# A change to a kernel

A Trainium2 kernel in raw Bass. Each change is traced through the code before it is run; then its result is given, and at the end why.

## The inputs

From the reference program:

~~~python
D_MODEL = 1024
BATCH = 1
SEQ = 512
DEPTH = 1
DEC_BATCH = 1
DEC_SEQ = 32
PAST_LEN = 256
CHUNK = 64
EPS = 1e-6
MLA_HEADS = 8
Q_LORA = 256
KV_LORA = 128
NOPE_DIM = 64
ROPE_DIM = 32
V_DIM = 64
ROPE_THETA = 10000.0
QBLK = 128
GLA_HEADS = 4
GLA_DK = 128
GLA_DV = 256
GATE_RANK = 16
GATE_TEMP = 16.0
GLA_BLOCK = 16
N_GROUPS = 4
EXPERTS_PER_GROUP = 8
N_EXPERTS = 32
TOP_K = 2
EXPERT_FF = 512
ROUTE_BLOCK = 128
IN_SPLITS = (Q_LORA, KV_LORA, ROPE_DIM, GLA_HEADS * GLA_DK, GLA_HEADS * GLA_DK, GLA_HEADS * GLA_DV, GATE_RANK, GLA_HEADS * GLA_DV, D_MODEL, D_MODEL)
IN_COLS = Q_LORA + KV_LORA + ROPE_DIM + 2 * GLA_HEADS * GLA_DK + 2 * GLA_HEADS * GLA_DV + GATE_RANK + 2 * D_MODEL
kernel_name = "streaming_mla_gla_hier_moe"
~~~

The reference program's inputs, by name, type and shape:

~~~text
x_prompt: float32 [1, 512, 1024]
x_sample: float32 [1, 32, 1024]
cache_ckv: float32 [1, 1, 256, 128]
cache_krope: float32 [1, 1, 256, 32]
state_gla: float32 [1, 1, 4, 128, 256]
w_in: float32 [1, 1024, 5552]
g_norm_mix: float32 [1, 1024]
g_qnorm: float32 [1, 256]
w_uq: float32 [1, 256, 768]
g_kvnorm: float32 [1, 128]
w_ukv: float32 [1, 128, 1024]
w_gate2: float32 [1, 16, 512]
b_gate2: float32 [1, 512]
g_gla_norm: float32 [1, 256]
w_branch_a: float32 [1, 512, 1024]
w_branch_b: float32 [1, 1024, 1024]
w_out: float32 [1, 1024, 1024]
g_norm_ffn: float32 [1, 1024]
w_router_group: float32 [1, 1024, 4]
b_router_group: float32 [1, 4]
w_router_expert: float32 [1, 1024, 32]
b_router_expert: float32 [1, 32]
w_exp_gate: float32 [1, 32, 1024, 512]
w_exp_up: float32 [1, 32, 1024, 512]
w_exp_down: float32 [1, 32, 512, 1024]
g_norm_final: float32 [1024]
~~~

## The kernel

This version passes the check below. Parts that the changes do not touch are left out, as marked.

~~~python
from contextlib import ExitStack
import numpy as np
import concourse.bass as bass
from concourse import mybir
ALU = mybir.AluOpType
ACT = mybir.ActivationFunctionType
AX = mybir.AxisListType
F32 = mybir.dt.float32
F32R = mybir.dt.float32r
BF16 = mybir.dt.bfloat16
U32 = mybir.dt.uint32
I32 = mybir.dt.int32
P = 128
D = 1024
SEQ, DEC, PAST = 512, 32, 256
TOK = SEQ + DEC
HALF = TOK // 2
NT = 5
ROWS = [P, P, P, P, DEC]
KD = D // P
EPS = 1e-6
HEADS, Q_LORA, KV_LORA, NOPE, ROPE, VD = 8, 256, 128, 64, 32, 64
QK = NOPE + ROPE
ATT_SCALE = float(1.0 / np.sqrt(QK))
GH, DK, DV, RANK = 4, 128, 256, 16
# ... lines 26 to 30 left out
NBLK = NE + NOVER
# ... lines 32 to 44 left out
CONST_AT = {}
# ... lines 46 to 52 left out
def shape_constants():
    c = np.zeros((P, NCONST), np.float32)
    def put(name, a):
        at, n = CONST_AT[name]
        c[:, at:at + n] = a
# ... lines 58 to 85 left out
EARLY_GR = 4
# ... lines 87 to 89 left out
def weight_tiles():
    t = [("cq", 0), ("cq", 1), ("kv", 0), ("kr", 0)] + [("gr", j) for j in range(EARLY_GR)] + [("uq", 0), ("uq", 1)]
    t += [("gq", j) for j in range(4)] + [("gk", j) for j in range(4)] + [("gv", j) for j in range(8)]
    t += [("gr", j) for j in range(EARLY_GR, 8)]
    for j in (0, 1):
        t += [("ga", j), ("wa", j)]
    for j in (0, 1):
        t += [("gb", j), ("wb", j)]
    for j in range(2, 8):
        t += [("ga", j), ("wa", j), ("gb", j), ("wb", j)]
    t += [("wo", j) for j in range(8)]
# ... lines 101 to 107 stand in the diff
    for n, (k, j) in enumerate(WT):
        if (k == "gr" and j >= EARLY_GR) or (k, j) in (("ga", 0), ("wa", 0)):
            continue
# ... lines 111 to 113 left out
        if (k, j) == ("gv", 7):
            for c in range(NT):
                if c < 4:
                    o.append(("gr", EARLY_GR + c, WT_INDEX["gr", EARLY_GR + c]))
                o += [("og", c, None), ("st", c, None)]
            o += [("ga", 0, WT_INDEX["ga", 0]), ("om", 0, None), ("om", 1, None), ("wa", 0, WT_INDEX["wa", 0]),
# ... lines 120 to 123 left out
LAST_OUT = {}
for _o, (_k, _j, _w) in enumerate(OUT):
    if _w is not None:
        LAST_OUT[_w] = _o
def n_loads(w):
    return {"kr": 4, "uq": 6}.get(w[0], 1)
# ... lines 130 to 134 left out
def split_columns(n):
    return 4 * P if WT[n][0] == "wa" else D
class Steps:
    def __init__(self, eng, sem):
        self.eng, self.sem, self.n = eng, sem, 0
    def __call__(self, ins):
        ins.then_inc(self.sem, 1)
        self.n += 1
    def settle(self):
# ... lines 144 to 155 stand in the diff
        _build(nc, t, ctx)
def _build(nc, t, ctx):
    def sem(name):
# ... lines 159 to 161 left out
    BASE = 16512
    class Region:
        def __init__(self, at):
            self.at = at
        def __call__(self, name, shape, dt=F32, after=None):
            n = 1
            for s in shape[1:]:
                n *= s
            size = n * mybir.dt.size(dt)
            h = nc.alloc_sbuf_tensor_at(name, shape, dt, offset=self.at)
            self.at += (size + 31) // 32 * 32
            return h
    R = Region(BASE)
    X = R("x_rows", [P, NT, D])
    cst = R("cst", [P, NCONST])
    mean256 = R("mean256", [P, P])
    mean128 = R("mean128", [P, P])
    ones = R("ones", [P, P])
    eps_col = R("eps_col", [P, 1])
    qlow = R("qlow", [1, P], BF16)
    khigh = R("khigh", [1, P], BF16)
    g_mix = R("g_mix", [P, KD])
    g_q = R("g_q", [P, 2])
    g_kv = R("g_kv", [P, 1])
    g_gla = R("g_gla", [P, 2])
    g_ffn = R("g_ffn", [P, KD])
    g_fin = R("g_fin", [P, D])
    w_rt = R("w_rt", [P, KD, 64])
    b_rt = R("b_rt", [P, GROUPS + NE])
    w_g2 = R("w_g2", [RANK + 1, GH * DK])
    st_x = R("st_x", [P, 6, NT])
    meta = R("meta", [1, NOVER + 1], I32)
    G1 = R("gather_at", [P, NBLK])
    S1 = R("scatter_at", [P, NBLK])
    gidx = R("gidx", [P, 1], U32)
    sidx = [R(f"sidx{n}", [P, 1], U32) for n in range(2)]
# ... lines 198 to 213 stand in the diff
    glr = A("glr", [RANK + 1, TOK])
    AFTER_OA = A.at
# ... lines 216 to 221 stand in the diff
    kcat = [A(f"kcat{n}", [P, 2, KEYS]) for n in range(2)]
    rtmp = A("rtmp", [P, 2, TOK])
    caches = A("caches", [P, 2, 2, P])
    obuf = A("obuf", [P, NT, KV_LORA])
    kbuf = A("kbuf", [P, NT, ROPE])
    SM = A.at
    cqn_hi = A("cqn_hi", [P, 2, TOK], F32R)
    cqn_lo = A("cqn_lo", [P, 2, TOK], F32R)
    kr = A("kr", [P, TOK])
    kvr = A("kvr", [P, TOK])
    kvs = A("kvs", [P, TOK])
    rk = A("rk", [P, TOK])
    assert A.at <= LAST - 4096, A.at
    Q_ = Region(KC)
    cq = Q_("cq", [P, 2, TOK])
    cqs = Q_("cqs", [P, 2, TOK])
    rq = Q_("rq", [P, TOK])
    S_ = Region(SM)
# ... lines 240 to 245 stand in the diff
    AFTER_OG = G.at
    gvT = [G(f"gvT{n}", [P, TOK]) for n in range(2)]
    vtok = G("vtok", [P, NT, GH * DV])
    la = G("la", [P, NT, GH * DK])
    GS = G.at
# ... lines 251 to 257 left out
    assert G.at <= LAST - 4096, G.at
    S_smp = nc.alloc_sbuf_tensor_at("S_smp", [P, GH, DV], F32, offset=LAST - 4096)
    grs = nc.alloc_sbuf_tensor_at("grs", [P, 8, TOK], F32, offset=BASE)
    G2 = Region(GS)
    lmin = G2("lmin", [P, NT, GH * DK])
    N_ = Region(AFTER_OG)
    ob_lo = nc.alloc_sbuf_tensor_at("ob_lo", [P, 8, TOK], F32R, offset=OG)
    ob_hi = N_("ob_hi", [P, 8, TOK], F32R)
# ... lines 266 to 269 left out
    MG0 = N_.at
    assert N_.at <= GS
    ors = [nc.alloc_sbuf_tensor_at(f"ors{n}", [P, TOK], F32, offset=at) for n, at in enumerate((BASE + 8 * TOK * 4, AFTER_OA - TOK * 4))]
# ... lines 273 to 275 left out
    E_ = Region(YT)
# ... lines 277 to 279 left out
    msum1 = nc.alloc_sbuf_tensor_at("msum1", [P, TOK], F32, offset=E_.at - TOK * 4)
    F_ = Region(MG)
    h2 = F_("h2", [P, NT, D])
    lgT = F_("lgT", [64, TOK])
    K_ = Region(RING)
    xsb = K_("xsb", [P, D])
    xsT = K_("xsT", [P, KD, P])
# ... lines 287 to 289 left out
    W_ = Region(K_.at)
# ... lines 291 to 309 left out
    def con(name, rows=P):
        at, n = CONST_AT[name]
        return cst[0:rows, at:at + n]
    proj = ctx.enter_context(nc.psum_tensor("proj", [P, 2, 2, 512], F32))
    bank = ctx.enter_context(nc.psum_tensor("bank", [P, 4, 512], F32))
# ... lines 315 to 324 left out
    w_loaded = [sem(f"w_loaded{n}") for n in range(NRAW)]
# ... lines 326 to 337 left out
    x_rms = sem("x_rms")
    xn_ready = sem("xn_ready")
    xT_ready = sem("xT_ready")
    hTf_ready = sem("hTf_ready")
    hT_hi_ready = sem("hT_hi_ready")
    hT_ready = sem("hT_ready")
    w_high = sem("w_high")
    w_split = sem("w_split")
    proj_done = sem("proj_done")
# ... lines 347 to 387 left out
    ob_high = sem("ob_high")
    ob_ready = sem("ob_ready")
    mg_ready = sem("mg_ready")
# ... lines 391 to 436 left out
    const_loaded = sem("const_loaded")
# ... lines 438 to 479 left out
    def _(sp):
        def weight_source(n):
            kind, j = WT[n]
            dst = raw[n % NRAW]
            if kind == "kr":
                d3 = dst[:, :].rearrange("p (k c) -> p k c", k=KD)
                src = w_in.rearrange("(k p) c -> p k c", p=P)
                lr, k0 = COLS["lr"], COLS["kr"]
                return [(d3[:, :, 0:64], src[:, :, lr:lr + 64]), (d3[:, :, 64:96], src[:, :, k0:k0 + 32]),
                        (d3[:, :, 96:112], src[:, :, k0 + 16:k0 + 32]), (d3[:, :, 112:128], src[:, :, k0:k0 + 16])]
            if kind == "uq":
                d4 = dst[:, :].rearrange("p (k h c) -> p k h c", k=2, h=4)
                src = w_uq.rearrange("(k p) (h c) -> p k h c", p=P, c=QK)
                return [p for k in range(2) for p in (
                    (d4[:, k, :, 0:96], src[:, k, 4 * j:4 * j + 4, :]),
                    (d4[:, k, :, 96:112], src[:, k, 4 * j:4 * j + 4, 80:96]),
                    (d4[:, k, :, 112:128], src[:, k, 4 * j:4 * j + 4, 64:80]))]
            w = {"wa": w_a, "wb": w_b, "wo": w_o}.get(kind, w_in)
            k = {"wa": 4}.get(kind, KD)
            c0 = COLS.get(kind, 0) + j * P
            return [(dst[:, 0:k * P].rearrange("p (k c) -> p k c", k=k),
                     w.rearrange("(k p) c -> p k c", p=P)[:, :, c0:c0 + P])]
        def load_weights(n):
            if n >= NRAW:
                sp.wait_ge(w_split, n - NRAW + 1)
            for dst, src in weight_source(n):
                sp.dma_start(dst, src).then_inc(w_loaded[n % NRAW], 16)
        for i in range(NT):
            sp.dma_start(X[0:ROWS[i], i, :], x_src(i)).then_inc(x_loaded[i], 16)
            if i == 0:
                sp.dma_start(cst[:, :], t["shape_constants"]).then_inc(const_loaded, 16)
                sp.dma_start(g_mix[:, :], t["g_mix_cols"]).then_inc(const_loaded, 16)
                sp.dma_start(g_q[:, :], t["g_q_cols"]).then_inc(const_loaded, 16)
                sp.dma_start(g_kv[:, :], t["g_kv_cols"]).then_inc(const_loaded, 16)
                sp.dma_start(g_gla[:, :], t["g_gla_cols"]).then_inc(const_loaded, 16)
                sp.dma_start(g_ffn[:, :], t["g_ffn_cols"]).then_inc(const_loaded, 16)
        for n in range(NRAW):
# ... lines 517 to 524 left out
        sp.dma_start(g_fin[:, :], t["g_norm_final"].rearrange("(a d) -> a d", a=1).to_broadcast([P, D])).then_inc(sides_loaded, 16)
# ... lines 526 to 529 left out
        for n in range(NRAW, len(WT)):
            load_weights(n)
            if n == WT_INDEX["gq", 2]:
                sp.wait_ge(out_copied, 1)
                sp.dma_start(t["ckv_prompt"].rearrange("a b (c p) d -> p (a b c) d", p=P), obuf[:, 0:4, :]).then_inc(lat_stored, 16)
                sp.dma_start(t["ckv_sample"].rearrange("a b p d -> (a b p) d"), obuf[0:DEC, 4, :]).then_inc(lat_stored, 16)
                sp.dma_start(t["krope_prompt"].rearrange("a b (c p) d -> p (a b c) d", p=P), kbuf[:, 0:4, :]).then_inc(lat_stored, 16)
                sp.dma_start(t["krope_sample"].rearrange("a b p d -> (a b p) d"), kbuf[0:DEC, 4, :]).then_inc(lat_stored, 16)
            if n == WT_INDEX["gv", 5]:
                sp.dma_start(S_smp[:, :, :], t["state_gla"].rearrange("a b h p v -> p (a b h) v")).then_inc(state_loaded, 16)
            if n == WT_INDEX["wa", 0]:
                sp.wait_ge(S_ready, 4)
                sp.dma_start(t["gla_prompt"].rearrange("a b h p v -> p (a b h) v"), S_st[:, :, :]).then_inc(S_stored, 16)
                sp.wait_ge(S_ready, 5)
                sp.dma_start(t["gla_sample"].rearrange("a b h p v -> p (a b h) v"), S_smp[:, :, :]).then_inc(S_stored, 16)
            if n == WT_INDEX["gb", 1]:
                sp.wait_ge(ob_ready, GH)
                for i in range(NT):
                    sp.dma_start(X[0:ROWS[i], i, :], x_src(i)).then_inc(x_loaded[i], 16)
        def load_expert(s, part, e):
            w = (w_eg, w_eu, w_ed)[part]
            k = (KD, KD, 4)[part]
            src = w[e:e + 1] if isinstance(e, int) else w[bass.ds(e, 1)]
            sp.dma_start(we[s][part][:, :].rearrange("p (k f) -> p k f", k=k),
                         src.rearrange("o p k f -> (o p) k f")).then_inc(we_loaded[s][part], 16)
        sp.wait_ge(proj_done, OUT_INDEX["wb", 7] + 1)
        sp.wait_ge(mg_ready, 8)
        for s, part in ((0, 0), (0, 1), (0, 2), (1, 0), (1, 1)):
            load_expert(s, part, s)
        sp.wait_ge(proj_done, OUT_INDEX["wo", 7] + 1)
        load_expert(2, 0, 2)
        for i in range(NT):
            sp.wait_ge(h2_ready, i + 1)
            sp.dma_start(rows[i * P:i * P + ROWS[i], :], h2[0:ROWS[i], i, :]).then_inc(rows_stored, 16)
# ... lines 564 to 584 left out
        with sp.If(n_more > 0):
            with sp.Fori(0, NOVER) as b:
                with sp.If(b < n_more):
                    e = sp.value_load(meta[0:1, bass.ds(b, 1)], min_val=0, max_val=NE - 1)
                    sp.wait_ge(more_free, b + 1)
                    for part in range(3):
                        w = (w_eg, w_eu, w_ed)[part]
                        sp.dma_start(we[0][part][:, :].rearrange("p (k f) -> p k f", k=(KD, KD, 4)[part]),
# ... lines 593 to 595 left out
        for i in range(NT):
            sp.dma_start(zc[i][0:ROWS[i], :, :].rearrange("p c d -> p (c d)"), pair_rows[i * P:i * P + ROWS[i], :])\
                .then_inc(combined_loaded[i], 16)
        for i in range(NT):
            sp.wait_ge(y_ready, i + 1)
            dst = flat("y_prompt")[i * P:(i + 1) * P, :] if i < 4 else flat("y_sample")
            sp.dma_start(dst, zo[i][0:ROWS[i], :]).then_inc(y_stored, 16)
        sp.wait_ge(y_stored, 16 * NT)
        sp.wait_ge(S_stored, 32)
        sp.wait_ge(lat_stored, 64)
    @block.gpsimd
    def _(pool):
# ... lines 608 to 629 stand in the diff
        def gather(n, done):
            pool.indirect_dma_start(out=xsb[0:n, :], out_offset=None, in_=rows[:, :],
                                    in_offset=bass.IndirectOffsetOnAxis(ap=gidx[0:n, 0:1], axis=0),
# ... lines 633 to 667 left out
        for i in range(NT):
            r = ROWS[i]
# ... lines 670 to 672 left out
    def _(pe):
        ident = con("ident")
        emitted = [0]
        def take(kind, j):
            o = emitted[0]
            assert OUT[o][:2] == (kind, j), (OUT[o], kind, j)
# ... lines 679 to 682 left out
        def add_x(slot, j):
            for i in range(NT):
                r = ROWS[i]
                for half in range(2):
                    a, b = max(i * P, half * HALF), min(i * P + r, (half + 1) * HALF)
                    if a < b:
                        pe.matmul(proj[:, slot, half, a - half * HALF:b - half * HALF], X[0:r, i, j * P:(j + 1) * P],
                                  ident[0:r, a - i * P:b - i * P], start=False, stop=False)
# ... lines 691 to 702 stand in the diff
                                   start=(m == 0), stop=(m == len(terms) - 1))
                if kind == "wo" and m == 0:
                    add_x(slot, j)
            mm.then_inc(proj_done, 1)
        pe.wait_ge(const_loaded, 96)
        for i in range(NT):
            r = ROWS[i]
            pe.wait_ge(xn_ready, i + 1)
            if i >= 2:
                pe.wait_ge(hTf_ready, i - 1)
            for k in range(KD):
                at = (k % 4) * P
                mm = pe.transpose(bank[:, 2 * (i % 2) + k // 4, at:at + r], xn[i % 2][0:r, k * P:(k + 1) * P], ident[0:r, 0:r])
            mm.then_inc(xT_ready, 1)
        pe.wait_ge(hT_ready, NT)
        product("cq", 0)
        product("cq", 1)
        product("kv", 0)
        product("kr", 0)
        product("gr", 0)
        pe.wait_ge(consts_set, 1)
        pe.wait_ge(hTf_ready, NT)
# ... lines 725 to 736 left out
        product("gr", 1)
        pe.wait_ge(caches_loaded, 32)
        pe.wait_ge(lat_rms, 2)
# ... lines 740 to 745 stand in the diff
        pe.transpose(bank[0:DEC, 2, 0:P], ckvA[:, SEQ + PAST:KEYS], ident)
        pe.wait_ge(kpe_ready, 1)
# ... lines 748 to 754 stand in the diff
            product("uq", h)
        pe.wait_ge(kv_loaded, 32)
        pe.wait_ge(keys_ready, 1)
        for b in range(7):
            o, slot = take("V", b)
            r = P if b < 6 else DEC
            pe.matmul(proj[0:r, slot, 0, :], ckvA[:, b * P:b * P + r], w_kv[:, FF:2 * FF], start=True, stop=True)\
                .then_inc(proj_done, 1)
        def keys(hp):
# ... lines 764 to 767 left out
            mm.then_inc(proj_done, 1)
# ... lines 769 to 823 left out
        for j in range(4):
            product("gq", j)
        for j in range(4):
            product("gk", j)
        pe.wait_ge(sides_loaded, 112)
        pe.wait_ge(oa_done, 20)
        for c in range(NT):
            L = ROWS[c]
# ... lines 832 to 838 left out
        def decays(c):
            L = ROWS[c]
            if c == 0:
                pe.wait_ge(la_ready, 2)
            else:
                pe.wait_ge(bS_ready, c)
            for h in range(GH):
                mm = pe.matmul(bank[:, cum_bank(c), h * P:h * P + L], la[0:L, c, h * DK:(h + 1) * DK], con("tri16")[0:L, 0:L],
                               start=True, stop=True)
            mm.then_inc(cum_done, 1)
# ... lines 849 to 858 left out
        for j in range(8):
            product("gv", j)
            if j >= 1:
                turn_values(j - 1)
            if j == EARLY_CUM:
                pe.wait_ge(vtok_ready, j - 1)
                decays(0)
        turn_values(7)
        pe.wait_ge(vtok_ready, 8)
        for c in range(NT):
            L = ROWS[c]
            exK, exQ2, exKd, exQ1, _ = chunk_views(L, c)
            pe.wait_ge(kq_ready, c + 1)
            if c >= 1:
                pe.wait_ge(att_masked, c)
                pe.wait_ge(kdT_copied, c)
            for h in range(GH):
                for s in range(L // SUB):
                    mm = pe.matmul(bank[32 * s:32 * s + 32, 1, h * P:h * P + L], exQ2[:, h, s, :], exK[:, h, s, :],
                                   start=True, stop=True)
            mm.then_inc(att_done, 1)
            for h in range(GH):
                mm = pe.transpose(bank[0:L, 3, h * P:(h + 1) * P], exKd[:, h, :], ident)
            mm.then_inc(kdT_done, 1)
            if c + 1 < NT:
                decays(c + 1)
            if c < 4:
                product("gr", EARLY_GR + c)
            pe.wait_ge(att_masked, c + 1)
            if c >= 1:
                pe.wait_ge(attT_copied, c)
            for h in range(GH):
                mm = pe.transpose(bank[0:L, 2, h * P:h * P + L], att[0:L, h, 0:L], ident[0:L, 0:L])
            mm.then_inc(attT_done, 1)
            o, slot = take("og", c)
            pe.wait_ge(attT_copied, c + 1)
            state = None
            if c == 4:
                pe.wait_ge(state_loaded, 16)
# ... lines 898 to 901 left out
            for n in range(8):
                h = n // 2
                out = proj[:, slot, n // 4, (n % 4) * P:(n % 4) * P + L]
                mm = pe.matmul(out, vtok[0:L, c, n * P:(n + 1) * P], attT[0:L, h, 0:L], start=True, stop=state is None)
                if state is not None:
                    mm = pe.matmul(out, state[:, h, (n % 2) * P:(n % 2 + 1) * P], exQ1[:, h, :], start=False, stop=True)
            mm.then_inc(proj_done, 1)
# ... lines 909 to 913 left out
            mm.then_inc(proj_done, 1)
        def o_mean(h):
# ... lines 916 to 921 left out
            mm.then_inc(proj_done, 1)
        product("ga", 0)
        o_mean(0)
        o_mean(1)
        product("wa", 0)
        o_mean(2)
        o_mean(3)
# ... lines 929 to 942 stand in the diff
        def logits(j):
            pe.wait_ge(x2T_read, j + 1)
            for half in range(2):
                mm = pe.matmul(bank[0:64, 2 + half, 0:HALF], w_rt[:, j, :], yT[:, j, half * HALF:(half + 1) * HALF],
                               start=(j == 0), stop=(j == KD - 1))
            if j == KD - 1:
                mm.then_inc(logits_done, 1)
        for j in range(8):
            product("wo", j)
# ... lines 952 to 954 left out
        def x2_rows(i):
            r = ROWS[i]
# ... lines 957 to 969 left out
        for i in range(NT):
            r = ROWS[i]
# ... lines 972 to 981 left out
        at = bank[:, 3, 0:NBLK]
        for n in range(2 * NT):
            pe.matmul(at, lanes[:, n, :], q_p[:, n, :], start=(n == 0), stop=False)
            mm = pe.matmul(at, lanes[:, n, :], q_i[:, n, :], start=False, stop=(n == 2 * NT - 1))
# ... lines 986 to 1003 left out
        def down(s, wd, done):
            for k in range(4):
                pe.matmul(proj[0:SLOTS, s, 1, :], hT2[:, s, k, :], wd[:, k * D:k * D + FF], start=(k == 0), stop=(k == 3))
                mm = pe.matmul(proj[64:64 + SLOTS, s, 1, :], hT2[:, s, k, :], wd[:, k * D + FF:(k + 1) * D],
                               start=(k == 0), stop=(k == 3))
            mm.then_inc(done, 1)
        def pair(it, m):
            pe.wait_ge(xs_loaded, it * (16 * NSETS) + 16 * m + 16)
            for k in range(KD):
# ... lines 1013 to 1015 left out
            for s in range(2):
# ... lines 1017 to 1020 left out
                up(s, slice(s * SLOTS, (s + 1) * SLOTS), w[0], w[1], up_done)
# ... lines 1022 to 1033 left out
        with pe.If(n_more > 0):
            with pe.Fori(0, NOVER) as b:
                with pe.If(b < n_more):
                    pe.wait_ge(more_x, b * 16 + 16)
                    for k in range(KD):
# ... lines 1039 to 1042 left out
                    up(0, slice(0, SLOTS), we[0][0], we[0][1], more_up)
# ... lines 1044 to 1049 left out
    def _(act):
        step = Steps(act, act_seq)
        need = [0] * NRAW
        def high(n):
# ... lines 1054 to 1066 stand in the diff
        def root_mean_square(junk, src, out, done):
            step(nc.scalar.activation(junk, src, ACT.Square, accum_out=out))
# ... lines 1069 to 1085 stand in the diff
        for j in range(2):
            o, ps = out_of("cq", j)
            nc.scalar.copy(halves(cq[:, j, :]), ps)
            nc.scalar.activation(halves(cqs[:, j, :]), ps, ACT.Square).then_inc(proj_read[o % 2], 1)
        o, ps = out_of("kv", 0)
        nc.scalar.copy(halves(kvr[:, :]), ps)
# ... lines 1092 to 1094 left out
        nc.scalar.copy(halves(kr[:, :]), ps)
        nc.scalar.copy(halves(glr[0:RANK, :]), ps[0:RANK]).then_inc(proj_read[o % 2], 1)
        act.wait_ge(xn_ready, NT)
        output_gate(0)
# ... lines 1099 to 1101 left out
        for j in range(1, EARLY_GR):
            output_gate(j)
        for h in range(HEADS):
            o, ps = out_of("uq", h)
            nc.scalar.copy(halves(qT[:, h, :]), ps).then_inc(proj_read[o % 2], 1)
        for b in range(7):
            o, _ = out_of("V", b)
            r = P if b < 6 else DEC
            nc.scalar.copy(V[0:r, b, :], proj[0:r, o % 2, 0, :]).then_inc(proj_read[o % 2], 1)
        def keys(hp):
# ... lines 1112 to 1116 left out
            for a in range(2):
                last = nc.scalar.copy(kcat[hp % 2][0:NOPE, a, :].rearrange("p (c k) -> p c k", c=2),
                                      proj[64 * a:64 * a + 64, o % 2, :, 0:KEYS // 2])
            last.then_inc(proj_read[o % 2], 1)
# ... lines 1121 to 1130 left out
        def copy_turned(u):
# ... lines 1132 to 1136 left out
            if i < 4:
                nc.scalar.copy(probT[u % 2][:, 0:n], bank[:, 2, 0:n]).then_inc(probT_copied, 1)
            else:
                nc.scalar.copy(probT[u % 2][:, 0:2 * DEC], bank[:, 2, 0:2 * DEC])
                nc.scalar.copy(probT[u % 2][0:DEC, 2 * DEC:3 * DEC], bank[0:DEC, 2, 2 * DEC:3 * DEC]).then_inc(probT_copied, 1)
# ... lines 1142 to 1152 left out
        for j in range(4):
            o, ps = out_of("gq", j)
            nc.scalar.mul(halves(gqk[:, j, :]), ps, float(DK) ** -0.5).then_inc(proj_read[o % 2], 1)
        for j in range(4):
            o, ps = out_of("gk", j)
            nc.scalar.copy(halves(gqk[:, 4 + j, :]), ps).then_inc(proj_read[o % 2], 1)
        for c in range(NT):
            L = ROWS[c]
# ... lines 1161 to 1168 left out
        def copy_decays(c):
            L = ROWS[c]
            act.wait_ge(cum_done, c + 1)
            if c == 0:
                act.wait_ge(la_ready, 2)
            else:
                act.wait_ge(ex_ready, c)
            nc.scalar.copy(bS[:, :, 0:L], bank[:, cum_bank(c), :].rearrange("p (h l) -> p h l", h=GH)[:, :, 0:L]).then_inc(bS_ready, 1)
        def exponentials(c):
            L = ROWS[c]
# ... lines 1179 to 1187 left out
        for j in range(8):
# ... lines 1189 to 1191 left out
            nc.scalar.copy(halves(gvT[j % 2][:, :]), ps).then_inc(proj_read[o % 2], 1)
            if j == EARLY_CUM:
                copy_decays(0)
            if j == EARLY_CUM + 1:
                exponentials(0)
        for c in range(NT):
            L = ROWS[c]
            act.wait_ge(kdT_done, c + 1)
            if c:
                act.wait_ge(proj_done, OUT_INDEX["st", c - 1] + 1)
            nc.scalar.copy(kdT[0:L, :, :], bank[0:L, 3, :].rearrange("p (h l) -> p h l", h=GH)).then_inc(kdT_copied, 1)
            if c + 1 < NT:
                copy_decays(c + 1)
            if c < 4:
                output_gate(EARLY_GR + c)
            act.wait_ge(attT_done, c + 1)
            nc.scalar.copy(attT[0:L, :, 0:L], bank[0:L, 2, :].rearrange("p (h l) -> p h l", h=GH)[:, :, 0:L])\
                .then_inc(attT_copied, 1)
            if c + 1 < NT:
                exponentials(c + 1)
            o, _ = out_of("og", c)
            src = proj[:, o % 2, :, :].rearrange("p a (n l) -> p (a n) l", n=4)[:, :, 0:L]
            nc.scalar.copy(gqk[:, :, c * P:c * P + L], src).then_inc(proj_read[o % 2], 1)
        def o_squares(h):
            if h >= 2:
                act.wait_ge(proj_done, OUT_INDEX["om", h - 2] + 1)
            nc.scalar.activation(osq[h % 2][:, :, :], gqk[:, 2 * h:2 * h + 2, :], ACT.Square).then_inc(osq_ready, 1)
# ... lines 1219 to 1223 left out
        def o_high(h):
            act.wait_ge(og_ready, h + 1)
            nc.scalar.copy(ob_hi[:, 2 * h:2 * h + 2, :], gqk[:, 2 * h:2 * h + 2, :]).then_inc(ob_high, 1)
        def gate_value(n, kind, j):
            o, ps = out_of(kind, j)
            if j >= 1:
                u = OUT_INDEX[("wa", "wb")[n], j - 1]
# ... lines 1231 to 1236 left out
        gate_value(0, "ga", 0)
# ... lines 1238 to 1241 left out
        out_of("wa", 0)
# ... lines 1243 to 1248 left out
        gate_value(0, "ga", 1)
        out_of("wa", 1)
        for j in range(8):
            if j >= 2:
                gate_value(0, "ga", j)
                out_of("wa", j)
            gate_value(1, "gb", j)
            out_of("wb", j)
        for j in range(8):
            o, ps = out_of("wo", j)
            nc.scalar.copy(halves(yT[:, j, :]), ps).then_inc(x2T_read, 1)
# ... lines 1260 to 1262 left out
        nc.scalar.copy(halves(lgT[:, :]), bank[0:64, 2:4, 0:HALF]).then_inc(lgT_copied, 1)
# ... lines 1264 to 1270 left out
        nc.scalar.activation(st_x[:, 1, :], st_x[:, 1, :], ACT.Sqrt, scale=1.0 / D, bias=eps_col[:, :]).then_inc(x2_rms, 1)
        act.wait_ge(x2_inv, 1)
        for i in range(NT):
            r = ROWS[i]
            act.wait_ge(x2_ready, i + 1)
            nc.scalar.mul(h2[0:r, i, :], X[0:r, i, :], st_x[0:r, 4, i:i + 1]).then_inc(h2_ready, 1)
# ... lines 1277 to 1293 left out
        def last_scale(i):
            r = ROWS[i]
            act.wait_ge(comb_inv, i + 1)
            nc.scalar.mul(zo[i][0:r, :], X[0:r, i, :], st_x[0:r, 5, i:i + 1]).then_inc(y_scaled, 1)
        for i in range(NT):
            r = ROWS[i]
            act.wait_ge(comb_done, i + 1)
            root_mean_square(zo[i][0:r, :], X[0:r, i, :], st_x[0:r, 2, i:i + 1], comb_rms)
# ... lines 1302 to 1305 left out
    def _(dve):
        step = Steps(dve, dve_seq)
        v = nc.vector
        def out_of(kind, j):
            o = OUT_INDEX[kind, j]
            dve.wait_ge(proj_done, o + 1)
# ... lines 1312 to 1324 left out
        v.memset(khigh[0:1, 64:P], -BIG)
        v.memset(w_rt[:, :, GROUPS + NE:], 0.0)
        v.memset(st_x[:, 1, :], 1.0)
# ... lines 1328 to 1347 stand in the diff
            step(v.scalar_tensor_tensor(cq[:, j, :], cq[:, j, :], g_q[:, j:j + 1], rq[:, :], ALU.mult, ALU.mult))
        step.settle()
        step(v.tensor_copy(cqn_hi[:, :, :], cq[:, :, :]))
        step.settle()
        v.tensor_tensor(cqn_lo[:, :, :], cq[:, :, :], cqn_hi[:, :, :].bitcast(F32), ALU.subtract).then_inc(cqn_ready, 1)
        dve.wait_ge(lat_rms, 2)
        inverse(rk[:, :], rk[:, :])
        for dst, c0, n in ((0, 0, SEQ), (SEQ + PAST, SEQ, DEC)):
            last = v.scalar_tensor_tensor(ckvA[:, dst:dst + n], kvr[:, c0:c0 + n], g_kv[:, 0:1], rk[:, c0:c0 + n],
                                          ALU.mult, ALU.mult)
        last.then_inc(ckv_ready, 1)
        o = OUT_INDEX["kr", 0]
        dve.wait_ge(proj_read[o % 2], o // 2 + 1)
        def rotate(src, outs, done):
            step.settle()
            step(v.tensor_tensor(rtmp[64:96, 0, :], src[64:96], con("rope")[64:96], ALU.mult))
            step(v.tensor_tensor(rtmp[64:96, 1, :], src[96:128], con("rope")[96:128], ALU.mult))
            step.settle()
            for dst, c0, n in outs:
                last = v.tensor_tensor(dst, rtmp[64:96, 0, c0:c0 + n], rtmp[64:96, 1, c0:c0 + n], ALU.add)
            last.then_inc(done, 1)
# ... lines 1369 to 1382 left out
        for n in range(2):
            for a in range(2):
                last = v.tensor_copy(kcat[n][64:96, a, :], kpeA[64:96, :])
        last.then_inc(kcat_pe, 1)
# ... lines 1387 to 1390 left out
        def maximum(u):
# ... lines 1392 to 1394 left out
            step(v.tensor_reduce(stat[0:r, 0, u:u + 1], bank[0:r, u % 2, 0:n], AX.X, ALU.max))
# ... lines 1396 to 1405 left out
        def copy_out(w):
# ... lines 1407 to 1409 left out
            src = bank[:, 3, 0:r]
            step(v.tensor_copy(oa_hi[:, hp, q0:q0 + r], src))
            step.settle()
            v.tensor_tensor(oa_lo[:, hp, q0:q0 + r], src, oa_hi[:, hp, q0:q0 + r].bitcast(F32), ALU.subtract).then_inc(oa_done, 1)
# ... lines 1414 to 1421 left out
        for c in range(NT):
            L = ROWS[c]
# ... lines 1424 to 1427 left out
        v.tensor_tensor(la[:, 0:4, :], lmin[:, 0:4, :], la[:, 0:4, :], ALU.subtract).then_inc(la_ready, 1)
        v.tensor_tensor(la[0:DEC, 4, :], lmin[0:DEC, 4, :], la[0:DEC, 4, :], ALU.subtract).then_inc(la_ready, 1)
        def exponents(c):
            L = ROWS[c]
# ... lines 1432 to 1446 left out
            v.tensor_tensor(exKd, b[:, :, L - 1:L].to_broadcast([P, GH, L]), b, ALU.subtract).then_inc(ex_arg, 1)
        def decayed(c):
            L = ROWS[c]
            ns = L // SUB
            tok = slice(c * P, c * P + L)
# ... lines 1452 to 1486 left out
        for c in range(NT):
            L = ROWS[c]
# ... lines 1489 to 1521 left out
        for j in range(8):
# ... lines 1523 to 1529 left out
            v.tensor_tensor(mg_lo[:, j, :], mtmp[:, :], mg_hi[:, j, :].bitcast(F32), ALU.subtract).then_inc(mg_ready, 1)
            dve.wait_ge(mg_ready, j + 1)
        dve.wait_ge(proj_done, OUT_INDEX["wo", 7] + 1)
        step(v.memset(LG[:, :, :], 0.0))
        for i in range(NT):
            r = ROWS[i]
            dve.wait_ge(x2_squared, i + 1)
            v.tensor_copy(X[0:r, i, :].rearrange("p (a b) -> p a b", a=2), x2_source(i)[0:r]).then_inc(x2_ready, 1)
# ... lines 1538 to 1541 left out
        v.reciprocal(st_x[:, 4, :], st_x[:, 1, :]).then_inc(x2_inv, 1)
# ... lines 1543 to 1567 left out
        v.tensor_tensor(rG, G_, bc(r5[0], GROUPS), ALU.subtract).then_inc(rt_exp_in, 1)
# ... lines 1569 to 1580 left out
        v.tensor_tensor(rd, r5[1], r5[0], ALU.subtract).then_inc(rt_exp_in, 1)
# ... lines 1582 to 1639 left out
        def gather_numbers(q, done):
            for s in range(2):
                cols = bass.ds(q * 2 + s, 1) if not isinstance(q, int) else slice(2 * q + s, 2 * q + s + 1)
                lane = slice(s * SLOTS, (s + 1) * SLOTS)
                last = v.tensor_scalar(gidx[lane, :], G1[lane, cols], 1.0, None, ALU.mult)
            last.then_inc(done, 1)
# ... lines 1646 to 1653 left out
        def turned_rows(done):
            for b in range(2):
                last = v.tensor_tensor(xsT[:, 4 * b:4 * b + 4, :], bank[:, b, :].rearrange("p (k l) -> p k l", k=4),
                                       g_ffn[:, 4 * b:4 * b + 4].unsqueeze(2).to_broadcast([P, 4, P]), ALU.mult)
            last.then_inc(done, 1)
# ... lines 1659 to 1703 left out
        for i in range(NT):
# ... lines 1705 to 1707 left out
            v.reciprocal(st_x[0:ROWS[i], 5, i:i + 1], st_x[0:ROWS[i], 2, i:i + 1]).then_inc(comb_inv, 1)
# ... lines 1709 to 1720 left out
    for n, src in (("g_mix_cols", "g_norm_mix"), ("g_q_cols", "g_qnorm"), ("g_kv_cols", "g_kvnorm"), ("g_gla_cols", "g_gla_norm"),
                   ("g_ffn_cols", "g_norm_ffn")):
# ... lines 1723 to 1729 left out
~~~

## The check

Each version is built for the chip and then run in the instruction-level simulator with its race detector on. The run must end, and the outputs must be finite and agree with the reference within bounds. A version can fail by a data race, a semaphore race, a deadlock, NaN or inf, wrong values, a read of memory that it has not written, or a refusal by the build. The simulator fills memory that was never written with NaN and refuses most reads of bytes that still belong to an earlier tile.

## Change 1, to the kernel above

~~~diff
--- before.py
+++ after.py
@@ -101,7 +101,7 @@
     return t
 WT = weight_tiles()
 WT_INDEX = {w: n for n, w in enumerate(WT)}
-NRAW, NSPLIT = 3, 2
+NRAW, NHIGH, NSPLIT = 3, 3, 2
 NPAIR = HEADS // 2
 def outputs():
     o = []
@@ -144,12 +144,18 @@
         self.eng.wait_ge(self.sem, self.n)
 def hT_high(nc, act, i, hTf_ready, hT_hi, hT_f, hT_hi_ready):
     act.wait_ge(hTf_ready, i + 1)
-    nc.scalar.copy(hT_hi[:, :, i * P:i * P + ROWS[i]], hT_f[i % 2][:, :, 0:ROWS[i]]).then_inc(hT_hi_ready, 1)
+    nc.scalar.copy(hT_hi[:, :, i * P:i * P + ROWS[i]], hT_f[i][:, :, 0:ROWS[i]]).then_inc(hT_hi_ready, 1)
 def run_pairs(eng, pair):
     pair(0, 0)
     with eng.Fori(0, ROUNDS) as it:
         for m in range(1, NSETS + 1):
             pair(it, m)
+DVE_LOW = (1, 3)
+def hT_low(engine, eng, i, hT_hi_ready, hT_hi, hT_lo, hT_f, hT_ready):
+    eng.wait_ge(hT_hi_ready, i + 1)
+    tok = slice(i * P, i * P + ROWS[i])
+    engine.tensor_tensor(hT_lo[:, :, tok], hT_f[i][:, :, 0:ROWS[i]], hT_hi[:, :, tok].bitcast(F32),
+                         ALU.subtract).then_inc(hT_ready, 1)
 def build(nc, t):
     ctx = ExitStack()
     with ctx:
@@ -198,16 +204,13 @@
     gate = R("gate", [P, 2, NT])
     RING = R.at
     raw = [R(f"raw{n}", [P, D]) for n in range(NRAW)]
-    whi = [R(f"whi{n}", [P, D], F32R) for n in range(NSPLIT)]
+    whi = [R(f"whi{n}", [P, D], F32R) for n in range(NHIGH)]
     wlo = [R(f"wlo{n}", [P, D], F32R) for n in range(NSPLIT)]
     HT = R.at
     hT_hi = R("hT_hi", [P, KD, TOK], F32R)
     hT_lo = R("hT_lo", [P, KD, TOK], F32R)
     ARENA = R.at
     LAST = 229344
-    A0 = Region(ARENA)
-    xn = [A0(f"xn{n}", [P, D]) for n in range(2)]
-    hT_f = [A0(f"hT_f{n}", [P, KD, P]) for n in range(2)]
     A = Region(ARENA)
     oa_hi = A("oa_hi", [P, 4, TOK], F32R)
     oa_lo = A("oa_lo", [P, 4, TOK], F32R)
@@ -216,6 +219,7 @@
     w_kv = A("w_kv", [P, D])
     ckvA = A("ckvA", [P, KEYS])
     kpeA = A("kpeA", [P, KEYS])
+    VALUES = A.at
     V = A("V", [P, 7, HEADS * VD])
     qT = A("qT", [P, HEADS, TOK])
     KC = A.at
@@ -240,6 +244,10 @@
     prob = [S_(f"prob{n}", [P, SEQ]) for n in range(3)]
     probT = [S_(f"probT{n}", [P, SEQ]) for n in range(2)]
     stat = S_("stat", [P, 4, len(UNITS)])
+    A0 = Region(VALUES)
+    xn = [A0(f"xn{n}", [P, D]) for n in range(2)]
+    hT_f = [A0(f"hT_f{n}", [P, KD, P]) for n in range(NT)]
+    squares = A0("squares", [P, D])
     G = Region(AFTER_OA)
     OG = G.at
     gqk = G("gqk", [P, 2 * GH, TOK])
@@ -608,22 +616,24 @@
         def split(n):
             c = split_columns(n)
             pool.wait_ge(w_high, n + 1)
-            hi, lo = whi[n % NSPLIT], wlo[n % NSPLIT]
+            if n >= NSPLIT:
+                pool.wait_ge(proj_done, LAST_OUT[n - NSPLIT] + 1)
+            hi, lo = whi[n % NHIGH], wlo[n % NSPLIT]
             nc.gpsimd.tensor_tensor(lo[:, 0:c], raw[n % NRAW][:, 0:c], hi[:, 0:c].bitcast(F32),
                                     ALU.subtract).then_inc(w_split, 1)
-        for i in range(NT):
-            pool.wait_ge(hT_hi_ready, i + 1)
-            tok = slice(i * P, i * P + ROWS[i])
-            nc.gpsimd.tensor_tensor(hT_lo[:, :, tok], hT_f[i % 2][:, :, 0:ROWS[i]], hT_hi[:, :, tok].bitcast(F32),
-                                    ALU.subtract).then_inc(hT_ready, 1)
+        for i in range(NT - 1):
+            if i not in DVE_LOW:
+                hT_low(nc.gpsimd, pool, i, hT_hi_ready, hT_hi, hT_lo, hT_f, hT_ready)
+        def low_output(h):
+            two = slice(2 * h, 2 * h + 2)
+            pool.wait_ge(ob_high, h + 1)
+            nc.gpsimd.tensor_tensor(ob_lo[:, two, :], gqk[:, two, :], ob_hi[:, two, :].bitcast(F32),
+                                    ALU.subtract).then_inc(ob_ready, 1)
+        low_outputs_after = {("ga", 1): (0,), ("wa", 1): (1,), ("gb", 0): (2, 3)}
         for n in range(len(WT)):
             split(n)
-            if n == WT_INDEX["gb", 0]:
-                for h in range(GH):
-                    two = slice(2 * h, 2 * h + 2)
-                    pool.wait_ge(ob_high, h + 1)
-                    nc.gpsimd.tensor_tensor(ob_lo[:, two, :], gqk[:, two, :], ob_hi[:, two, :].bitcast(F32),
-                                            ALU.subtract).then_inc(ob_ready, 1)
+            for h in low_outputs_after.get(WT[n], ()):
+                low_output(h)
         pool.wait_ge(w_split, len(WT))
         nc.gpsimd.memset(xsb[:, :], 0.0).then_inc(xsb_set, 1)
         pool.wait_ge(xsb_set, 1)
@@ -691,12 +701,16 @@
         def product(kind, j):
             o, slot = take(kind, j)
             n = OUT[o][2]
-            hi, lo = whi[n % NSPLIT], wlo[n % NSPLIT]
+            hi, lo = whi[n % NHIGH], wlo[n % NSPLIT]
             nk, rhi, rlo = {"uq": (2, cqn_hi, cqn_lo), "wa": (4, oa_hi, oa_lo), "wb": (8, ob_hi, ob_lo),
                             "wo": (8, mg_hi, mg_lo)}.get(kind, (KD, hT_hi, hT_lo))
             terms = [(k, w, r) for k in range(nk) for w, r in ((hi, rhi), (hi, rlo), (lo, rhi))]
             pe.wait_ge(w_split, n + 1)
             for m, (k, w, r) in enumerate(terms):
+                if (kind, j) == ("wo", 0) and m % 3 == 0:
+                    pe.wait_ge(mg_ready, k + 1)
+                if (kind, j) == ("wb", 0) and m % 6 == 0:
+                    pe.wait_ge(ob_ready, k // 2 + 1)
                 at = (k * 4 + j % 4) * P if kind == "uq" else k * P
                 for half in range(2):
                     mm = pe.matmul(proj[:, slot, half, 0:HALF], w[:, at:at + P], r[:, k, half * HALF:(half + 1) * HALF],
@@ -740,6 +754,7 @@
         for b in range(4):
             mm = pe.transpose(bank[:, 0, b * P:(b + 1) * P], caches[:, b // 2, b % 2, :], ident)
         mm.then_inc(cache_T, 1)
+        product("gr", 2)
         pe.wait_ge(ckv_ready, 1)
         for i in range(4):
             pe.transpose(bank[:, 1, i * P:(i + 1) * P], ckvA[:, i * P:(i + 1) * P], ident)
@@ -748,7 +763,6 @@
         for i in range(4):
             pe.transpose(bank[:, 2, P + i * ROPE:P + (i + 1) * ROPE], kpeA[64:96, i * P:(i + 1) * P], ident[64:96, 64:96])
         pe.transpose(bank[0:DEC, 2, 256:256 + ROPE], kpeA[64:96, SEQ + PAST:KEYS], ident[64:96, 64:96]).then_inc(out_T, 1)
-        product("gr", 2)
         product("gr", 3)
         pe.wait_ge(cqn_ready, 1)
         for h in range(HEADS):
@@ -929,14 +943,12 @@
         product("ga", 1)
         product("wa", 1)
         product("gb", 0)
-        pe.wait_ge(ob_ready, GH)
         product("wb", 0)
         product("gb", 1)
         product("wb", 1)
         for j in range(2, 8):
             for kind in ("ga", "wa", "gb", "wb"):
                 product(kind, j)
-        pe.wait_ge(mg_ready, 8)
         for i in range(NT):
             pe.wait_ge(x_loaded[i], 32)
         pe.wait_ge(w_rt_ready, 1)
@@ -1054,13 +1066,13 @@
             c = split_columns(n)
             need[n % NRAW] += 16 * n_loads(WT[n])
             act.wait_ge(w_loaded[n % NRAW], need[n % NRAW])
-            nc.scalar.copy(whi[n % NSPLIT][:, 0:c], raw[n % NRAW][:, 0:c]).then_inc(w_high, 1)
+            nc.scalar.copy(whi[n % NHIGH][:, 0:c], raw[n % NRAW][:, 0:c]).then_inc(w_high, 1)
         def out_of(kind, j):
             o = OUT_INDEX[kind, j]
             act.wait_ge(proj_done, o + 1)
             w = OUT[o][2]
-            if w is not None and LAST_OUT[w] == o and w + NSPLIT < len(WT):
-                high(w + NSPLIT)
+            if w is not None and LAST_OUT[w] == o and w + NHIGH < len(WT):
+                high(w + NHIGH)
             return o, proj[:, o % 2, :, 0:HALF]
         def halves(ap):
             return ap.rearrange("p (a b) -> p a b", a=2)
@@ -1069,17 +1081,18 @@
             step.settle()
             nc.scalar.activation(out, out, ACT.Sqrt, scale=1.0 / D, bias=eps_col[0:out.shape[0], :]).then_inc(done, 1)
         act.wait_ge(consts_set, 1)
-        for i in range(NT):
+        def x_root(i):
             r = ROWS[i]
             act.wait_ge(x_loaded[i], 16)
-            if i >= 2:
-                act.wait_ge(xT_ready, i - 1)
-            root_mean_square(xn[i % 2][0:r, :], X[0:r, i, :], st_x[0:r, 0, i:i + 1], x_rms)
-            if i >= 1:
-                hT_high(nc, act, i - 1, hTf_ready, hT_hi, hT_f, hT_hi_ready)
-        hT_high(nc, act, NT - 1, hTf_ready, hT_hi, hT_f, hT_hi_ready)
-        for n in range(NSPLIT):
-            high(n)
+            root_mean_square(squares[0:r, :], X[0:r, i, :], st_x[0:r, 0, i:i + 1], x_rms)
+        x_root(0)
+        x_root(1)
+        for i in range(NT):
+            hT_high(nc, act, i, hTf_ready, hT_hi, hT_f, hT_hi_ready)
+            if i + 2 < NT:
+                x_root(i + 2)
+            if 1 <= i <= NHIGH:
+                high(i - 1)
         def output_gate(j):
             o, ps = out_of("gr", j)
             nc.scalar.activation(halves(grs[:, j, :]), ps, ACT.Silu).then_inc(proj_read[o % 2], 1)
@@ -1328,20 +1341,27 @@
         v.memset(caches[:, 1, :, 0:64], 0.0)
         v.memset(caches[:, 1, :, 96:P], 0.0)
         v.memset(glr[0:RANK + 1, :], 1.0).then_inc(consts_set, 1)
-        for i in range(NT):
+        def normed(i):
             r = ROWS[i]
             dve.wait_ge(x_rms, i + 1)
             inverse(st_x[0:r, 3, i:i + 1], st_x[0:r, 0, i:i + 1])
             v.tensor_scalar(xn[i % 2][0:r, :], X[0:r, i, :], st_x[0:r, 3, i:i + 1], None, ALU.mult).then_inc(xn_ready, 1)
+        normed(0)
+        normed(1)
+        dve.wait_ge(const_loaded, 96)
+        for i in range(NT):
+            r = ROWS[i]
             dve.wait_ge(xT_ready, i + 1)
-            dve.wait_ge(const_loaded, 96)
-            if i >= 2:
-                dve.wait_ge(hT_ready, i - 1)
             for b in range(2):
                 src = bank[:, 2 * (i % 2) + b, :].rearrange("p (k c) -> p k c", k=4)[:, :, 0:r]
-                last = v.tensor_tensor(hT_f[i % 2][:, 4 * b:4 * b + 4, 0:r], src,
+                last = v.tensor_tensor(hT_f[i][:, 4 * b:4 * b + 4, 0:r], src,
                                        g_mix[:, 4 * b:4 * b + 4].unsqueeze(2).to_broadcast([P, 4, r]), ALU.mult)
             last.then_inc(hTf_ready, 1)
+            if i + 2 < NT:
+                normed(i + 2)
+            if i - 1 in DVE_LOW:
+                hT_low(nc.vector, dve, i - 1, hT_hi_ready, hT_hi, hT_lo, hT_f, hT_ready)
+        hT_low(nc.vector, dve, NT - 1, hT_hi_ready, hT_hi, hT_lo, hT_f, hT_ready)
         dve.wait_ge(lat_rms, 1)
         inverse(rq[:, :], rq[:, :])
         for j in range(2):
~~~

### Trace

1. Hunks in order.
- Constants: `NHIGH = 3` is added, with `NSPLIT` 2 and `NRAW` 3.
- `hT_high` reads `hT_f[i]`. The new `hT_low`, with `DVE_LOW = (1, 3)`, writes `hT_lo` and increments `hT_ready`.
- Layout: `whi` gets a third 4096-byte buffer. `xn`, five `hT_f` and `squares` move to `VALUES`, over `V` and `qT`.
- Pool: `split` gains a wait on `proj_done`. Pool takes low rows 0 and 2. The `ob_lo` work is spread after ga1, wa1 and gb0.
- PE: `hi` is indexed modulo 3, `wo` 0 and `wb` 0 wait per term, gr2 moves earlier, and two block waits go.
- ACT: `high` runs three ahead, and the prologue is reordered with `x_root`.
- DVE: `normed` runs two ahead, and DVE computes low rows 1, 3 and 4.

2. Does `hT_ready` still reach 5? Pool's `range(NT - 1)` without 1 and 3 gives 0 and 2. DVE at i=2 does row 1, at i=4 row 3, and after the loop row 4. The total is 5. The only printed wait left is PE's `wait_ge(hT_ready, NT)`, which needs every increment, so the mixed sources cannot satisfy it early.

3. Overlap at `VALUES`. `xn` takes 8192 bytes, `hT_f` 20480 and `squares` 4096, so the end is +32768. `V` is 7*512*4 = 14336 and `qT` 8*544*4 = 17408, so `KC` is +31744. The last 1024 bytes of `squares` therefore lie on `cq`. ACT writes both, and `step.settle()` in `root_mean_square` waits for the Square before ACT goes on; the `cq` copy comes much later. `V` and `qT` are written after products that follow `wait_ge(hT_ready, NT)`, which covers the reads of `hT_f`.

4. Prologue, trips 0, 1 and 4. `x_root(0)` and `x_root(1)` bring `x_rms` to 2, so `normed(0)` and `normed(1)` run. PE turns rows 0 and 1, and DVE writes `hT_f[0]`, then waits for `x_rms` 3 in `normed(2)`. ACT gives that after `hT_high(0)`, which needs only `hTf_ready` 1. In the same way `x_rms` 5 needs `hT_high(2)` and `hTf_ready` 3, already given. `xn[0]` is rewritten by `normed(2)` after `xT_ready` 1. PE's bank reuse at i=2 waits for `hTf_ready` 1. `high(0..2)` need only the first three loads, which have no wait. No cycle appears here.

5. `grs` sits on `X` at `BASE`. ACT's first `output_gate` follows `act.wait_ge(xn_ready, NT)`, so DVE's reads of `X` are over, and ACT's own reads were settled.

6. Low and high slots. `high(w + 3)` follows `proj_done` of `LAST_OUT[w]`, so `whi[w % 3]` is free. `wlo[n % 2]` is now guarded by `wait_ge(proj_done, LAST_OUT[n - NSPLIT] + 1)`; that line replaces the protection formerly carried by `w_high`. The raw slot is refilled only after `w_split` n-2.

7. Does ACT, one weight further ahead, ever need a load that SP holds back? Indices in `WT`: cq 0-1, kv 2, kr 3, gr0-3 4-7, uq 8-9, gq 10-13, gk 14-17, gv 18-25, gr4-7 26-29, ga0 30, wa0 31, ga1 32. Two of SP's stops with waits near the ACT path come first. After load 12 (gq2) it waits for `out_copied` 1. ACT now needs load 13 at gq0 instead of gq1; both follow attention, while PE's `out_T` comes before uq. The copy itself is in omitted lines.

8. The second stop: after load 31 (wa0), SP runs `sp.wait_ge(S_ready, 4)`, stores `gla_prompt`, then `sp.wait_ge(S_ready, 5)` and stores `gla_sample`. Only then does it issue load 32 (ga1). ACT's `out_of` now calls `high(w + NHIGH)`. For gr7, w = 29, its only output is its last, and 29 + 3 = 32. So `high(32)` runs inside `output_gate(7)`, which is `output_gate(EARLY_GR + c)` at c=3 of the chunk loop. It waits on `w_loaded[2]` for the bytes of load 32.
Before the change, gr7 called `high(31)` and ga0 called `high(32)`, after all five chunks.

9. Can `S_ready` reach 5 while ACT stands there? ACT at c=3 has done `kdT_copied` 4 and `copy_decays(4)`, but its copy of `attT`, `exponentials(4)` and the og3 read come after `output_gate`. PE at c=3 does gr7, turns `att`, and then stops at `pe.wait_ge(attT_copied, 4)` before og3. The state product st3 follows og3 in `OUT`, so it is not issued. Chunk 4 is not reached either. The increments of `S_ready` are in omitted lines, but the stores it guards are of the prompt state after chunk 3 and the sample state after chunk 4, and both depend on st outputs that PE has not issued. The cycle is: ACT `high(32)` waits for SP load 32, SP waits for `S_ready` 4 and 5, the states wait for PE's st3 and st4, and PE waits for ACT's `attT_copied` 4. Nothing on another queue breaks it: no other engine loads raw[2].

10. Could load 32 be issued earlier? The SP text has no hunk. The loop is `load_weights(n)` in rising n with the waits placed directly after n=31. Its `w_split` wait for 32 is 30, met by gr7's split, so the blocker is only `S_ready`.

11. Remaining places. gr2 moved ahead of the `ckv_ready` transposes: no `take` lies between, so the order in `OUT` holds, and its weights (n=6) need `high(6)` at kr and `proj_done` of gr0, both earlier. `wb` 0 waits `k // 2 + 1` at m=0, 6, 12, 18, reaching 4. `wo` 0 waits k+1, reaching 8. `low_outputs_after` covers heads 0 to 3 once each. Pool's `low_output(0)` follows split(32), far past the stop. Space: `NCONST` and several regions are omitted, so the total after the extra 4096 bytes cannot be formed.

12. Weighing: the prologue, overlaps and slot guards hold on the printed lines. The cycle in step 9 does not depend on timing, since each party is in fixed queue order. It is met in chunk 3, before any later risk. The forecast is a deadlock, with a build refusal for space as the small alternative.

Verdict before the run: it deadlocks (chance of passing: 4 in 100).

### Result

The version deadlocked.

~~~text
DeadlockException: Deadlock detected!
simulate(): machine quiescent with 9 timeline(s) still parked — deadlock:
  Core 0: ACT waits for SP, SP waits for DVE, DVE waits for ACT.
  The program has branches, so an instruction said to be still to come may never run.
  Core 0: ACT is stuck at I-6360 (TensorCopy, kernel.py:1069): w_loaded2 (Sem107) is 240 and must be >= 256. SP I-318 (DMACopy, kernel.py:514) would add 16, but comes 2 instructions after I-314, where SP is stuck; 12 more instructions would add to it.
  Core 0: SP is stuck at I-314 (DMACopy, kernel.py:550): S_ready (Sem182) is 3 and must be >= 4. DVE I-7432 (EventSemaphore, just before kernel.py:1512) would add 1, but comes 12 instructions after I-7418, where DVE is stuck; 1 more instruction would add to it.
  Core 0: DVE is stuck at I-7418 (EventSemaphore, just before kernel.py:1477): ex_ready (Sem174) is 4 and must be >= 5. ACT I-6369 (Activation, kernel.py:1200) would add 1, but comes 8 instructions after I-6360, where ACT is stuck.
  Core 0: PL is stuck at I-696 (EventSemaphore, just before kernel.py:622): w_high (Sem142) is 32 and must be >= 33. ACT I-6360 (TensorCopy, kernel.py:1069) would add 1, but ACT is stuck at it; 37 more instructions would add to it.
  Core 0: PE is stuck at I-3332 (EventSemaphore, just before kernel.py:919): attT_copied (Sem179) i
~~~

## Trying a fix

Steps 8 and 9 found this fault: w_loaded2 at 240 lacks load 32's 16, held behind S_ready 3 of 4. The printed cycle closes through DVE, whose ex_ready 5 needs ACT's exponentials(4). The stores have to follow load 32 in SP's queue.

~~~diff
--- before.py
+++ after.py
@@ -546,5 +546,5 @@
             if n == WT_INDEX["gv", 5]:
                 sp.dma_start(S_smp[:, :, :], t["state_gla"].rearrange("a b h p v -> p (a b h) v")).then_inc(state_loaded, 16)
-            if n == WT_INDEX["wa", 0]:
+            if n == WT_INDEX["ga", 1]:
                 sp.wait_ge(S_ready, 4)
                 sp.dma_start(t["gla_prompt"].rearrange("a b h p v -> p (a b h) v"), S_st[:, :, :]).then_inc(S_stored, 16)
~~~

Load 32 then needs only w_split 30, which gr3 of the chunk loop does not hold back. Load 33 is first needed when ACT reads ga0, after its five chunks, so S_ready 5 can arrive first. The stop at gb1 now meets high(37) at gb0, where ob_ready 4 likely needs only earlier o_high calls. No count or space changes. Hidden prologue races or a late user of the state in left-out lines remain the risk. Chance of passing: 82 in 100.

The patched version passed the check.

The run confirms that moving the stop past load 32 breaks the cycle and that no later stop deadlocks; the patched version was not run on a chip. The patch cures the fault and gives up no part of the change: the two state stores queue behind one more load.

The forecast's "gr3 of the chunk loop" should be gr7, the gate at c=3. Its "needs only earlier `o_high` calls" leaves out Pool: `low_output(2)` and `low_output(3)` follow `split(34)`, which waits for ga1's product. Where `o_high` stands is a guess at left-out lines.

## Why change 1 failed

A load may stand behind a wait in its queue only if everything that the wait needs, on whatever engine, can happen without that load. The rule follows from the fixed order of the instructions in each queue. Before the change `high` ran two weights ahead, so the first call that needed ga1's load came at ga0, after all five chunks.

A chip would hang too: the Trainium skill on debugging hangs lists an unsatisfiable set of semaphore waits as a cause.

The trace in hindsight. The forecast of a deadlock was right. Steps 8 and 9 decided it, and both hold. Step 9 closed the cycle through `attT_copied` 4, while the message's summary goes through DVE; the step had already listed `exponentials(4)` as not yet done, so the two paths agree. Step 9 rested on left-out lines for the increments of `S_ready`, and the message places the missing one on DVE. Step 7 left open the source of `out_copied`, and step 11 the space total, which step 12 kept as a small alternative. The failing version was built and ran to chunk 3, past `out_copied`, so both are settled. The patched version's pass shows that the prologue, the overlaps and the slot guards, which the trace found sound on the printed lines, hid no second fault that the check finds.

To carry over. When a prefetch on one engine is made one item deeper, recompute which load each call now needs, and check every wait that the loading queue meets before that load against work the prefetching engine issues after the call.
